# A change to a kernel

A Trainium2 kernel in raw Bass. Each change is traced through the code before it is run; then its result is given, and at the end why.

## The inputs

From the reference program:

~~~python
D_MODEL = 1024
BATCH = 1
SEQ = 512
DEPTH = 1
CHUNK = 64
Q_BLOCK = 128
MEM_LEN = 256
SB_HEADS = 8
SB_HEAD_DIM = 64
SB_W = SB_HEADS * SB_HEAD_DIM
RET_HEADS = 8
RET_QK_DIM = 64
RET_V_DIM = 128
RET_QK_W = RET_HEADS * RET_QK_DIM
RET_V_W = RET_HEADS * RET_V_DIM
ROPE_BASE = 10000.0
IN_SPLITS = (SB_W, SB_W, SB_W, RET_QK_W, RET_QK_W, RET_V_W, RET_V_W, D_MODEL, D_MODEL)
IN_W = sum(IN_SPLITS)
X_HEADS = 4
X_HEAD_DIM = D_MODEL // X_HEADS
N_EXPERTS = 32
TOP_K = 4
D_FF = D_MODEL
SWIGLU_LIMIT = 7.0
SWIGLU_ALPHA = 1.702
EXPERT_BLOCK = 128
NORM_EPS = 1e-5
kernel_name = "hybrid_stickbreak_retention_xattn_moe"
_drawn_inputs = setup_inputs
def setup_inputs(seed: int = 0) -> dict:
    key = jax.random.key(seed)
    ks = jax.random.split(key, 20)
    f32 = jnp.float32
    def w(k, shape, fan_in):
        return jax.random.normal(k, shape, f32) * fan_in ** -0.5
    def gain(k, shape):
        return 1.0 + 0.02 * jax.random.normal(k, shape, f32)
    L = DEPTH
    return {
        "x": jax.random.normal(ks[0], (BATCH, SEQ, D_MODEL), f32),
        "mem": jax.random.normal(ks[1], (BATCH, MEM_LEN, D_MODEL), f32),
        "g_mix": gain(ks[2], (L, D_MODEL)),
        "w_in": w(ks[3], (L, D_MODEL, IN_W), D_MODEL),
        "w_sb_o": w(ks[4], (L, SB_W, D_MODEL), SB_W),
        "w_ret_o": w(ks[5], (L, RET_V_W, D_MODEL), RET_V_W),
        "w_mix_out": w(ks[6], (L, D_MODEL, D_MODEL), D_MODEL),
        "g_xattn": gain(ks[7], (L, D_MODEL)),
        "g_mem": gain(ks[8], (L, D_MODEL)),
        "w_cq": w(ks[9], (L, D_MODEL, D_MODEL), D_MODEL),
        "w_ckv": w(ks[10], (L, D_MODEL, 2 * D_MODEL), D_MODEL),
        "w_co": w(ks[11], (L, D_MODEL, D_MODEL), D_MODEL),
        "g_moe": gain(ks[12], (L, D_MODEL)),
        "w_router": w(ks[13], (L, D_MODEL, N_EXPERTS), D_MODEL),
        "b_router": 0.01 * jax.random.normal(ks[14], (L, N_EXPERTS), f32),
        "w_exp_in": w(ks[15], (L, N_EXPERTS, D_MODEL, 2 * D_FF), D_MODEL),
        "b_exp_in": 0.01 * jax.random.normal(ks[16], (L, N_EXPERTS, 2 * D_FF), f32),
        "w_exp_out": w(ks[17], (L, N_EXPERTS, D_FF, D_MODEL), D_FF),
        "b_exp_out": 0.01 * jax.random.normal(ks[18], (L, N_EXPERTS, D_MODEL), f32),
        "g_final": gain(ks[19], (D_MODEL,)),
    }
def setup_inputs(seed=0):
    import zlib
    import numpy as np
    out = dict(_drawn_inputs(seed))
    spreads = {}
    factors = {'g_xattn': 3.022,
     'g_mem': 4.384,
     'b_exp_in': 37.054,
     'b_exp_out': 42.805,
     'g_final': 8.027,
     'g_moe': 5.034,
     'b_router': 7.202}
    for name, (base, spread) in spreads.items():
        noise = np.random.default_rng([zlib.crc32(name.encode()), seed]).standard_normal(out[name].shape)
        drawn = base * np.exp(spread * noise) if base else spread * noise
        out[name] = __import__('jax').numpy.asarray(drawn.astype(out[name].dtype))
    for name, factor in factors.items():
        out[name] = (out[name] * factor).astype(out[name].dtype)
    return out
~~~

## The kernel

This version passes the check below. Parts that the changes do not touch are left out, as marked.

~~~python
import itertools
from contextlib import ExitStack
import numpy as np
import concourse.bass as bass
from concourse import mybir
ALU = mybir.AluOpType
ACT = mybir.ActivationFunctionType
F32 = mybir.dt.float32
F32R = mybir.dt.float32r
BF16 = mybir.dt.bfloat16
U32 = mybir.dt.uint32
AX = mybir.AxisListType
P = 128
T = 512
TT = T // P
D = 1024
KT = D // P
# ... lines 18 to 22 left out
NE = 32
TOPK = 4
# ... lines 25 to 29 left out
GR = 3
# ... lines 31 to 43 left out
RAW = 4
CH = 2048
PC = CH // 2
SPL = 6
# ... lines 48 to 52 left out
EC = W1 + W2
# ... lines 54 to 58 left out
PAIRS = HEADS // 2
UNITS = [(p, kb) for p in range(PAIRS) for kb in (3, 2, 1, 0)]
# ... lines 61 to 136 left out
def layer_kernel(nc, x, mem, g_mix, w_in, w_sb_o, w_ret_o, w_mix_out, g_xattn, g_mem, w_cq, w_ckv, w_co,
                 g_moe, w_router, b_router, w_exp_in, b_exp_in, w_exp_out, b_exp_out, g_final,
                 c_mats, c_rot, c_dec, c_tok, out):
    slabs, DENSE, outs_total = lay_slabs()
    assert DENSE % RAW == 0
    DP = 2 * DENSE
    h_rows = nc.dram_tensor("h_rows", [T, D], F32, kind="Internal").ap()
    y_main = nc.dram_tensor("y_main", [LAST_ROW, D], F32, kind="Internal").ap()
    y_big, y_small = y_main[0:(BIG - 1) * CAP, :], y_main[(BIG - 1) * CAP:LAST_ROW, :]
    y_over = nc.dram_tensor("y_over", [(NC - NE) * CAP, D], F32, kind="Internal").ap()
    with ExitStack() as ctx:
        def sb(name, shape, dt=F32):
            return ctx.enter_context(nc.sbuf_tensor(name, shape, dt))
        def sem(name):
            return ctx.enter_context(nc.semaphore(name))
        dense = ExitStack()
        def early(name, shape, dt=F32):
# ... lines 154 to 159 stand in the diff
        raw = early("raw", [P, RAW, CH])
        wh = early("wh", [P, SPL, PC], F32R)
        wl = early("wl", [P, SPL, PC], F32R)
        oph = early("oph", [P, KT * T], F32R)
        opl = early("opl", [P, KT * T], F32R)
        acts = early("acts", [P, 3072], F32R)
        bias = early("bias", [P, BC], F32R)
# ... lines 167 to 174 stand in the diff
        ss, rstd = small[:, 24:28], small[:, 28:32]
        msum, mrstd = small[:, 32:34], small[:, 34:36]
        retstat = small[:, 36:60]
# ... lines 178 to 183 left out
        def w_(a, n):
            return work[:, a:a + n]
        def view(a, tiles, n):
            return w_(a, tiles * n).rearrange("p (t n) -> p t n", t=tiles)
        neg_from, neg_ones, rot_swap = (w_(14976 + P * n, P) for n in range(3))
        x_nat = view(0, TT, D)
        q_sb, k_sb, v_sb = view(0, 4, T), view(2048, 4, T), view(4096, TT, 512)
        soft = w_(6144, RING * 1024).rearrange("p (r h n) -> p r h n", r=RING, h=2)
        wts = w_(9216, RING * 1024).rearrange("p (r h n) -> p r h n", r=RING, h=2)
        q_r, k_r, v_r = view(12800, 4, T), view(2560, 4, T), view(4608, TT, D)
        y_r = view(8704, TT, D)
        cosine, sine = w_(0, T), w_(T, T)
        rot_tmp = view(1024, 2, T)
        decay = view(14848, 2, 2 * P)
        scores = view(0, 2, 1280)
        m_sb, m_ret = view(0, KT, T), view(4096, KT, T)
        res = view(8192, TT, D)
        xs2 = view(0, TT, D)
        q_x, k_x, v_x = view(0, KT, T), view(4096, KT, M), view(6144, MT, D)
        mem_nat = view(12288, MT, D)
        prob = view(12288, 4, M)
        prob_t = view(13312, 2, MT * T)
# ... lines 206 to 212 left out
        h_nat = view(0, TT, D)
        h_t = view(4096, 4, T)
        g_moe_b = w_(7168, D)
        mats2 = view(12288, 4, P)
        before, ones, iota, exp_rows = (mats2[:, n, :] for n in range(4))
        fill = {3: mats2[:, 0, 0:CAP], 2: mats2[:, 1, 0:LOW]}
        logit = view(12800, TT, NE)
        before_b, ones_b = (w_(15104 + 64 * n, 64).bitcast(BF16) for n in range(2))
# ... lines 221 to 227 stand in the diff
        for name, n in (("top", 32), ("topi", 32), ("idxf", 16), ("gate", 16), ("gsum", 4), ("grec", 4), ("nmax", 4),
                        ("rk", 16), ("jj", 16), ("rowf", 16), ("rowi", 16), ("oh", 512), ("sel", 128),
                        ("rank", 128), ("slot", 128), ("cnt", 32), ("slots", TT * NC), ("brt", 32), ("tabi", 32),
                        ("nov", 1), ("tokf", 2 * TT),
                        ("jm", 16), ("gate2", 16), ("rowj", 16), ("key", 32), ("ord", 32), ("base", 32), ("shift", 32),
                        ("apart", 16), ("glast", 4), ("rlast", 4), ("glate", 4), ("rlate", 4), ("tmpl", 16)):
# ... lines 234 to 240 stand in the diff
        gate = names["gate"].rearrange("p (t n) -> p t n", t=TT)
        rowi, rowj = names["rowi"].bitcast(U32), names["rowj"].bitcast(U32)
        oh = names["oh"].rearrange("p (t k e) -> p t k e", t=TT, k=TOPK)
        oh2 = moe[:, 1792:2304].rearrange("p (t k e) -> p t k e", t=TT, k=TOPK)
        sel = names["sel"].rearrange("p (t e) -> p t e", t=TT)
        rank = names["rank"].rearrange("p (t e) -> p t e", t=TT)
        slot = names["slot"].rearrange("p (t e) -> p t e", t=TT)
# ... lines 248 to 251 left out
        larger = moe[:, 1792:1792 + NE * NE].rearrange("p (e f) -> p e f", e=NE)
        holder = moe[0:1, 2816:2816 + NE * NE].rearrange("p (e f) -> p e f", e=NE)
        place = moe[:, 3840:3840 + NE]
        place_n = moe[:, 3872:3872 + NE]
        order_f = moe[0:1, 3904:3904 + NE]
        OB = (BLK - 1) * NE
        ov_ex, ov_pos, ov_c = (names["oh"][0:1, OB * n:OB * n + OB] for n in range(3))
        ov_tab = names["oh"][0:1, 3 * OB:3 * OB + OVER]
        def m_(a, n):
            return moe[:, a:a + n]
        xrows = moe[0:CAP, 0:D]
        def x_t(g):
            return m_(1024, KT * 32 * g).rearrange("p (k n) -> p k n", k=KT)
        def act_t(g):
            return m_(3328, g * 256).rearrange("p (h j s n) -> p h j s n", h=2, j=g, s=4)
        glu_s = m_(1792, GR * 256).rearrange("p (j a n) -> p j a n", j=GR, a=2)
        act_n = m_(2560, GR * 256).rearrange("p (j a n) -> p j a n", j=GR, a=2)
        y_sb = m_(4096, GR * 256).rearrange("p (j n) -> p j n", j=GR)
        pick = m_(4864, TT * CAP // 2).bitcast(BF16).rearrange("p (t n) -> p t n", t=TT)
        pick_f = m_(4096, TT * CAP).rearrange("p (t n) -> p t n", t=TT)
        tok_b = m_(5056, TT).bitcast(BF16).rearrange("p (t c) -> p t c", t=TT)
# ... lines 273 to 291 stand in the diff
        op_l = opl[:, :].rearrange("p (t n) -> p t n", t=KT)
        op2_h = op2[:, 0:2048].rearrange("p (t n) -> p t n", t=4)
        op2_l = op2[:, 2048:4096].rearrange("p (t n) -> p t n", t=4)
        opm_h = op2[:, 0:2048].rearrange("p (t n) -> p t n", t=KT)
# ... lines 296 to 298 left out
        w_landed = [sem(f"w_landed{n}") for n in range(RAW)]
        w_ring = [sem(f"w_ring{n}") for n in range(FIRST)] + w_landed[0:SLOTS - FIRST]
        w_hi, w_lo, w_used = sem("w_hi"), sem("w_lo"), sem("w_used")
# ... lines 302 to 311 left out
        z_done, soft_raw, soft_done, zc_done, wexp_done, wts_done, o_done, o_hi, o_lo = (
            sem(n) for n in ("z_done", "soft_raw", "soft_done", "zc_done", "wexp_done", "wts_done", "o_done", "o_hi", "o_lo"))
# ... lines 314 to 317 left out
        n_sq, n_inv, n_sqrt, n_xs = (sem(n) for n in ("n_sq", "n_inv", "n_sqrt", "n_xs"))
# ... lines 319 to 324 left out
        nat_ready, h_stored, b_one, b_hi, b_lo = (sem(n) for n in ("nat_ready", "h_stored", "b_one", "b_hi", "b_lo"))
# ... lines 326 to 339 left out
        def dense_source(g):
# ... lines 341 to 343 left out
            half, name = g - s.chunk0, s.name
            order = list(slabs)
            if order.index(name) < 13:
                src, col = w_in[0], order.index(name)
            else:
                src = {"so": w_sb_o, "ro": w_ret_o, "mo": w_mix_out, "mk": w_ckv, "mv": w_ckv,
# ... lines 350 to 355 stand in the diff
            if c < W1:
                return w_exp_in[0, bass.ds(e, 1), c * P:(c + 1) * P, :].rearrange("o p n -> p (o n)")
            q = c - W1
            return w_exp_out[0, bass.ds(e, 1), 2 * P * q:2 * P * q + 2 * P, :].rearrange("o (p a) n -> p (o a n)", a=2)
        UP0 = DP + W1
        UPS, DOWNS = DP + W1 - W2, DP + W1 + EC
        LAST = DP + NE * EC
# ... lines 363 to 370 left out
        def pair_out_act(act, p):
            act.wait_ge(o_done, 4 * p + 4)
            nc.scalar.activation(op2_h[:, p, :], ps[:, 6, :], ACT.Copy).then_inc(o_hi, 1)
        def cross_hi(act, hd):
            for dt in range(2):
                act.wait_ge(xo_done, 2 * hd + dt + 1)
                nc.scalar.activation(op_h[:, 2 * hd + dt, :], ps[:, 6 + dt, :], ACT.Copy).then_inc(op_hi, 1)
        def pair_out_dve(dve, p):
            dve.wait_ge(o_hi, p + 1)
            nc.vector.tensor_tensor(op2_l[:, p, :], ps[:, 6, :], op2_h[:, p, :], ALU.subtract).then_inc(o_lo, 1)
        def cross_lo(dve, hd):
            for dt in range(2):
                k = 2 * hd + dt
                dve.wait_ge(op_hi, 5 * KT + k + 1)
                nc.vector.tensor_tensor(op_l[:, k, :], ps[:, 6 + dt, :], op_h[:, k, :], ALU.subtract).then_inc(op_lo, 1)
# ... lines 386 to 397 left out
        def _(sp):
            for t in range(TT):
                sp.dma_start(x_nat[:, t, :], x[0, t * P:(t + 1) * P, :]).then_inc(in_x[t], 16)
            for g in range(DENSE):
                if g >= RAW:
                    sp.wait_ge(w_lo, 2 * (g - RAW + 1))
                sp.dma_start(raw[:, g % RAW, :].rearrange("p (a n) -> p a n", a=4),
                             dense_source(g)).then_inc(w_landed[g % RAW], 16)
            def load(e, c, s):
                sp.dma_start(held(s), expert_chunk(e, c)).then_inc(w_ring[s], 16)
# ... lines 408 to 420 stand in the diff
                elif s == FIRST + 2:
                    sp.wait_ge(h_stored, 16 * TT)
                    sp.wait_ge(xt_made, 1)
# ... lines 424 to 427 left out
            def expert_at(n):
                return sp.value_load(order[0:1, bass.ds(n, 1)], min_val=0, max_val=NE - 1)
            def refill(e, c, k, turn=0):
                sp.wait_ge(w_used, turn + (DP + k - SLOTS + 1))
# ... lines 432 to 434 left out
            sp.wait_ge(order_ready, 1)
            with sp.Fori(0, (NE - 2) // TURN) as m:
                some = [expert_at(m * TURN + (1 + i)) for i in range(TURN + 1)]
                for i in range(TURN):
                    for c in range(W1):
                        refill(some[i + 1], c, up_chunk(2 + i, c), m * (TURN * EC))
                    for q in range(W2):
                        refill(some[i], W1 + q, down_chunk(1 + i, q), m * (TURN * EC))
# ... lines 443 to 445 left out
            sp.wait_ge(w_used, DP + CHUNKS - SLOTS)
            load(final, EC - 1, (CHUNKS - 1) % SLOTS)
            sp.wait_ge(route_done, 2)
            n = sp.value_load(n_over, min_val=0, max_val=OVER)
            for tt in range(TT):
                sp.wait_ge(f_last, tt + 1)
                sp.dma_start(out[0, tt * P:(tt + 1) * P, :], o_sb[:, tt, :]).then_inc(stored[tt % 2], 16)
            with sp.If(n > 0):
                sp.wait_ge(row_used, (TT - 1) * TOPK)
                with sp.Fori(0, OVER) as j:
                    with sp.If(j < n):
                        b = sp.value_load(table[0:1, bass.ds(j, 1)], min_val=0, max_val=OB - 1)
                        sp.wait_ge(w_used, j * EC + (DP + NE * EC))
                        for c in range(EC):
                            load(b % NE, c, c)
                sp.wait_ge(stored[0], 32)
                sp.wait_ge(stored[1], 32)
                for tt in range(TT):
                    sp.wait_ge(f_last, TT + tt + 1)
                    sp.dma_start(out[0, tt * P:(tt + 1) * P, :], o_sb[:, tt, :]).then_inc(stored[tt % 2], 16)
                sp.wait_ge(stored[0], 64)
                sp.wait_ge(stored[1], 64)
            sp.wait_ge(stored[0], 32)
            sp.wait_ge(stored[1], 32)
        @block.gpsimd
        def _(pool):
# ... lines 472 to 475 left out
            pool.dma_start(w_(14976, 3 * P).rearrange("p (c n) -> p c n", c=3),
# ... lines 477 to 480 left out
            for step in range(len(UNITS) + 2):
                if step < len(UNITS):
# ... lines 483 to 487 left out
            pool.wait_ge(o_done, len(UNITS))
# ... lines 489 to 498 left out
            pool.dma_start(res, x[0].rearrange("(t p) d -> p t d", p=P)).then_inc(in_res, 16)
# ... lines 500 to 502 left out
            pool.dma_start(w_rt, w_router[0].rearrange("(k p) e -> p k e", p=P)).then_inc(in_rt, 16)
# ... lines 504 to 507 left out
            for r in range(3):
                rows = slice(32 * r, 32 * r + 32)
                pool.dma_start(bias_f[rows, 0:2 * D], b_exp_in[0]).then_inc(in_bias, 16)
                pool.dma_start(bias_f[rows, 2 * D:3 * D], b_exp_out[0]).then_inc(in_bias, 16)
            pool.wait_ge(in_bias, 96)
            nc.gpsimd.tensor_scalar(bias_f[0:96, D:2 * D], bias_f[0:96, D:2 * D], 1.0, None, ALU.add).then_inc(b_one, 1)
            pool.wait_ge(in_rt, 32)
            nc.gpsimd.tensor_tensor(w_rt, w_rt, g_moe_c.unsqueeze(2).to_broadcast([P, KT, NE]), ALU.mult).then_inc(rt_ready, 1)
# ... lines 516 to 559 left out
            pool.wait_ge(w_used, DP + up_chunk(NE - 1, W1))
            pool.wait_ge(gl_made, 1)
            pool.wait_ge(y_stored, (NE - 2) * 64)
            def early_row(u):
                pool.indirect_dma_start(out=y_rows[u], out_offset=None, in_=y_main,
# ... lines 565 to 576 left out
            with pool.If(n > 0):
                pool.wait_ge(at_made, NE)
                pool.wait_ge(n_sq, 18 + TT)
                nc.gpsimd.memset(xrows, 0.0).then_inc(zero_ready, 1)
                pool.wait_ge(zero_stored, 16)
                with pool.Fori(0, OVER) as j:
                    with pool.If(j < n):
# ... lines 584 to 589 left out
                        gather_rows(GR)
# ... lines 591 to 594 left out
                for u in range(TT * TOPK):
                    if u >= ROWS:
                        pool.wait_ge(over_used, u - ROWS + 1)
                    pool.indirect_dma_start(out=y_rows[u % ROWS], out_offset=None, in_=y_over,
                                            in_offset=bass.IndirectOffsetOnAxis(ap=rowj[:, u:u + 1], axis=0)
                                            ).then_inc(row_in[u % ROWS], 16)
                pool.wait_ge(over_used, TT * TOPK)
        @block.scalar
# ... lines 603 to 615 stand in the diff
                    if 2 * s.chunk0 + c + AHEAD < DP:
                        split(2 * s.chunk0 + c + AHEAD)
                    if c in meanwhile:
# ... lines 619 to 621 left out
                for t in range(s.tiles):
                    if t < s.tiles - 1:
                        act.wait_ge(tile_done, s.tile0 + t + 1)
                    else:
                        act.wait_ge(w_used, 2 * (s.chunk0 + s.chunks))
                    f(t).then_inc(tile_out["act"], 1)
            def norm_stats(xv, tiles, acc, rs, sq0, inv_n, junk=ps[:, 6:8, :].rearrange("p a n -> p (a n)")):
                for t in range(tiles):
                    if t:
                        act.wait_ge(n_sq, sq0 + t)
                    nc.scalar.activation(junk, xv[:, t, :], ACT.Square,
                                         accum_out=acc[:, t:t + 1]).then_inc(n_sq, 1)
                act.wait_ge(n_inv, inv_n)
                nc.scalar.activation(rs, rs, ACT.Sqrt).then_inc(n_sqrt, 1)
            def operand_hi(dst, n0, tiles, cols, gain=None, first_tr=0, first=0):
                for k in range(first, tiles):
                    act.wait_ge(tr_done, first_tr + k + 1)
                    src = ps[:, 4 + k % 4, 0:cols]
                    nc.scalar.activation(dst[:, k, :], src, ACT.Copy,
                                         scale=1.0 if gain is None else gain[:, k:k + 1]).then_inc(op_hi, 1)
            act.preload_act_table_set("sqrt_and_others")
            for t in range(TT):
                act.wait_ge(in_x[t], 16)
                if t:
                    act.wait_ge(n_sq, t)
                nc.scalar.activation(ps[:, 0:2, :].rearrange("p a n -> p (a n)"), x_nat[:, t, :], ACT.Square,
                                     accum_out=ss[:, t:t + 1]).then_inc(n_sq, 1)
# ... lines 649 to 658 left out
            def copy(dst, scale=1.0):
                def f(t):
                    return nc.scalar.activation(dst[:, t, :], ps[:, t, 0:dst.shape[2]], ACT.Copy, scale=scale)
# ... lines 662 to 664 left out
            def fill_out(name, dst, t, nth):
# ... lines 666 to 668 left out
                else:
                    act.wait_ge(w_used, 2 * (sl.chunk0 + sl.chunks))
                nc.scalar.activation(dst[:, t, :], ps[:, 7, :], ACT.Copy).then_inc(tile_out["act"], 1)
            act.preload_act_table_set("natural_log_exp_and_others")
            for step in range(len(UNITS) + 3):
                if step < len(UNITS):
                    p, kb = UNITS[step]
# ... lines 676 to 687 left out
                if 2 <= step < len(UNITS) + 2:
                    u = step - 2
                    n_u = T - P * UNITS[u][1]
                    act.wait_ge(zc_done, u + 1)
# ... lines 692 to 713 left out
            for h in range(HEADS):
# ... lines 715 to 718 left out
                for t in range(TT):
                    act.wait_ge(ro_out, 4 * h + t + 1)
                    yv = y_r[:, t, h * P:(h + 1) * P]
                    nc.scalar.activation(yv, yv, ACT.Copy, scale=rs[:, t:t + 1]).then_inc(y_done, 1)
# ... lines 723 to 735 left out
            norm_stats(mem_nat, MT, msum, mrstd, 4, 5, w_(14336, D))
# ... lines 737 to 740 left out
            act.wait_ge(w_used, 2 * slabs["ro1"].chunk0 + 4)
            for k in range(KT):
                act.wait_ge(tile_out["dve"], (slabs["ro0"].out0 if k < 4 else slabs["ro1"].out0 - 4) + k + 1)
                nc.scalar.activation(op_h[:, k, :], m_sb[:, k, :], ACT.Copy).then_inc(op_hi, 1)
# ... lines 745 to 747 left out
            norm_stats(res, TT, ss, rstd, 6, 6)
            for n in range(2):
                def into(t, n=n):
                    return nc.scalar.activation(k_x[:, 4 * n + t, :], ps[:, t, 0:M], ACT.Copy)
                take(f"mk{n}", into)
            for n in range(2):
                def into(t, n=n):
                    return nc.scalar.activation(v_x[:, t, n * 512:(n + 1) * 512], ps[:, t, :], ACT.Copy)
                take(f"mv{n}", into)
            operand_hi(op_h, 32, KT, T, gxat_c, 3 * KT)
            for n in range(2):
                def into(t, n=n):
                    return nc.scalar.activation(q_x[:, 4 * n + t, :], ps[:, t, :], ACT.Copy, scale=XD ** -0.5)
# ... lines 761 to 770 left out
            for part in range(3):
                if part:
                    act.wait_ge(b_lo, part)
                nc.scalar.activation(bias_b[0:96 - 32 * part, :], bias_f[0:96 - 32 * part, :], ACT.Copy).then_inc(b_hi, 1)
            act.preload_act_table_set("sqrt_and_others")
            def squares(half):
# ... lines 777 to 783 stand in the diff
                if k == 4:
                    act.wait_ge(lg_half, 1)
                nc.scalar.activation(h_t[:, k % 4, :], ps[:, ROUTER_BANK[k], :], ACT.Copy).then_inc(ht_out, 1)
            def first_tiles():
# ... lines 788 to 803 left out
            nc.scalar.activation(logit_t, ps[:, 4, :], ACT.Copy).then_inc(lgt_out, 1)
# ... lines 805 to 813 left out
            def x_keep(n, g):
                act.wait_ge(xt_made, n + 1)
                nc.scalar.activation(x_t(g).rearrange("p (b k) n -> p b k n", b=2),
                                     ps[:, 6:8, 0:4 * CAP].rearrange("p b (k n) -> p b k n", k=4)[:, :, :, 0:32 * g], ACT.Copy).then_inc(xt_kept, 1)
# ... lines 818 to 823 left out
            def act_keep(n, g):
                act.wait_ge(at_made, n + 1)
                nc.scalar.activation(act_t(g).rearrange("p h j s n -> p h (j s n)"), ps[:, 6:8, 0:g * P], ACT.Copy,
                                     scale=1.0 / ALPHA).then_inc(at_kept, 1)
            def y_evict(n, g, down_end, stores, y=y_sb):
                act.wait_ge(w_used, down_end)
                if stores is not None:
                    act.wait_ge(y_stored, stores * 64)
                if g > 2:
                    nc.scalar.activation(y[:, 2, :], ps[:, 5, 0:256], ACT.Copy).then_inc(y_third, 1)
                nc.scalar.activation(y[:, 0:2, :], ps[:, 4, :].rearrange("p (j n) -> p j n", j=2), ACT.Copy).then_inc(y_kept, 1)
# ... lines 835 to 854 left out
            def step(p, m, i):
                gate_silu(p, CYCLE[i])
                x_keep(p + 1, CYCLE[(i + 1) % 3])
                y_place(p - 1, CYCLE[i - 1], sorted_place(m, i - 1) if i else m + (BIG - 1), p * EC + (DOWNS - EC))
                act_keep(p, CYCLE[i])
            def last_step(p):
                gate_silu(p, CYCLE[2])
                act.wait_ge(gl_made, 1)
                nc.scalar.activation(gate_l, ps[:, 2, :], ACT.Copy).then_inc(gl_kept, 1)
                nc.scalar.activation(gate_30[:, 0, :], ps[:, 3, :], ACT.Copy).then_inc(gl_kept, 1)
                nc.scalar.activation(gate_30[:, 1:3, :], ps[:, 6:8, :], ACT.Copy).then_inc(gl_kept, 1)
                y_evict(p - 1, CYCLE[1], p * EC + (DOWNS - EC), None, y_30)
                act_keep(p, CYCLE[2])
                act.wait_ge(w_used, LAST)
                nc.scalar.activation(y_last, ps[:, 7, :], ACT.Copy).then_inc(y_kept, 1)
            gate_silu(2, CYCLE[0])
            x_keep(3, CYCLE[1])
            y_place(1, groups(1), 1, EC + DOWNS)
# ... lines 873 to 881 left out
            def last_square(t, more=0):
                nc.scalar.activation(junk, res[:, t, :], ACT.Square,
                                     accum_out=ss[:, t:t + 1]).then_inc(n_sq, 1)
# ... lines 885 to 892 left out
            with act.If(n > 0):
                act.preload_act_table_set("silu_and_others")
                act.wait_ge(zero_ready, 1)
                act.dma_start(y_over.rearrange("(c p) d -> p c d", p=CAP),
                              xrows.unsqueeze(1).to_broadcast([CAP, NC - NE, D])).then_inc(zero_stored, 16)
                with act.Fori(0, OVER) as j:
                    with act.If(j < n):
                        b = act.value_load(table[0:1, bass.ds(j, 1)], min_val=0, max_val=OB - 1)
                        x_keep(j + NE, GR)
                        gate_silu(j + NE, GR)
                        act_keep(j + NE, GR)
                        y_evict(j + NE, GR, j * EC + (LAST + EC), j + (NE - 2))
                        y_send(j + NE, GR, y_over, NC - NE, b)
# ... lines 906 to 908 left out
                    last_square(t, TT)
        @block.vector
        def _(dve):
# ... lines 912 to 919 stand in the diff
                    if 2 * s.chunk0 + c + AHEAD < DP:
                        split(2 * s.chunk0 + c + AHEAD)
                    if c in meanwhile:
# ... lines 923 to 925 left out
                for t in range(s.tiles):
                    if t < s.tiles - 1:
                        dve.wait_ge(tile_done, s.tile0 + t + 1)
                    else:
                        dve.wait_ge(w_used, 2 * (s.chunk0 + s.chunks))
                    f(t).then_inc(tile_out["dve"], 1)
            def norm_scale(xv, dst, tiles, acc, rs, sq_n, inv_n):
                dve.wait_ge(n_sq, sq_n)
                chain(nc.vector.tensor_scalar(rs, acc, 1.0 / D, EPS, ALU.mult, ALU.add))
# ... lines 935 to 939 left out
            def operand_lo(dst, hi, n0, tiles, cols, gain=None, first=0):
                for k in range(first, tiles):
                    dve.wait_ge(op_hi, n0 + k + 1)
                    src = ps[:, 4 + k % 4, 0:cols]
                    if gain is None:
                        ins = nc.vector.tensor_tensor(dst[:, k, :], src, hi[:, k, :], ALU.subtract)
                    else:
                        ins = nc.vector.scalar_tensor_tensor(dst[:, k, :], src, gain[:, k:k + 1], hi[:, k, :],
                                                             ALU.mult, ALU.subtract)
                    ins.then_inc(op_lo, 1)
            for t in range(TT):
                dve.wait_ge(n_sq, t + 1)
                chain(nc.vector.tensor_scalar(rstd[:, t:t + 1], ss[:, t:t + 1], 1.0 / D, EPS, ALU.mult, ALU.add))
# ... lines 953 to 965 left out
            for step in range(len(UNITS) + 3):
                if step < len(UNITS):
                    p, kb = UNITS[step]
# ... lines 969 to 973 left out
                if step < len(UNITS):
                    dve.wait_ge(soft_done, step + 1)
                    if p >= 1 and kb == 3:
                        dve.wait_ge(zc_done, 4 * p)
# ... lines 978 to 981 left out
                    for hh in range(2):
                        high, low = soft_parts(hh, kb)
                        ins = nc.vector.tensor_tensor(low, z[:, hh, :], high, ALU.subtract)
# ... lines 985 to 1017 left out
            def normed(g):
# ... lines 1019 to 1033 left out
                for t in range(TT):
                    yv = y_r[:, t, g * P:(g + 1) * P]
                    nc.vector.scalar_tensor_tensor(yv, bank[:, t, :], mv[:, 0, t:t + 1], yv,
                                                   ALU.subtract, ALU.mult).then_inc(ro_out, 1)
# ... lines 1038 to 1068 left out
            for k in range(KT):
                dve.wait_ge(op_hi, 3 * KT + k + 1)
                nc.vector.tensor_tensor(op_l[:, k, :], m_sb[:, k, :], op_h[:, k, :], ALU.subtract).then_inc(op_lo, 1)
# ... lines 1072 to 1108 left out
            for n in range(2):
# ... lines 1110 to 1113 left out
                if n == 0:
                    for part in range(2):
                        rows = slice(0, 64 - 32 * part)
                        dve.wait_ge(b_hi, part + 1)
                        nc.vector.tensor_tensor(bias_f[rows, :], bias_f[rows, :], bias_b[rows, :], ALU.subtract).then_inc(b_lo, 1)
            dve.wait_ge(n_sq, 18)
# ... lines 1120 to 1342 left out
            def swiglu(n, g, up_end, first=False):
                dve.wait_ge(w_used, up_end)
# ... lines 1345 to 1387 left out
            def add_last(t):
# ... lines 1389 to 1393 left out
                nc.vector.tensor_tensor(res[:, t, :], ps[:, 2 * t:2 * t + 2, :].rearrange("p a n -> p (a n)"), res[:, t, :],
                                        ALU.add).then_inc(last_used, 1)
            def last_rstd(t, more=0):
                dve.wait_ge(n_sq, 19 + t + more)
                chain(nc.vector.tensor_scalar(rstd[:, t:t + 1], ss[:, t:t + 1], 1.0 / D, EPS, ALU.mult, ALU.add))
                chain.wait()
                nc.vector.reciprocal(rstd[:, t:t + 1], rstd[:, t:t + 1]).then_inc(n_inv, 1)
            def last_norm(t, more=0):
                dve.wait_ge(n_sqrt, 8 + t + more)
                nc.vector.scalar_tensor_tensor(o_sb[:, t, :], res[:, t, :], rstd[:, t:t + 1], g_fin_b,
# ... lines 1404 to 1417 left out
            with dve.If(n > 0):
                with dve.Fori(0, OVER) as j:
                    with dve.If(j < n):
                        b = dve.value_load(table[0:1, bass.ds(j, 1)], min_val=0, max_val=OB - 1)
                        choose(b + NE, GR, iota[:, 0:CAP])
                        dve.wait_ge(x_in, j * 16 + (NE - 1) * 16)
                        index(j + NE, GR)
                        swiglu(j + NE, GR, j * EC + (LAST + W1))
                for u in range(TT * TOPK):
# ... lines 1427 to 1431 left out
                    nc.vector.scalar_tensor_tensor(res[:, u // TOPK, :], y_rows[u % ROWS], g2[:, u:u + 1],
                                                   res[:, u // TOPK, :], ALU.mult, ALU.add).then_inc(over_used, 1)
# ... lines 1434 to 1440 left out
        def _(pe):
# ... lines 1442 to 1444 left out
                return nc.tensor.matmul(o, a_lo_, b_hi_, start=False, stop=stop)
            def project(name, oh_, ol_, ready=None, meanwhile={}, free={}):
                s = slabs[name]
# ... lines 1448 to 1454 stand in the diff
                            pe.wait_ge(tile_out[owner], count)
                        if c == 0 and t in free:
                            pe.wait_ge(*free[t])
                        for a in range(2):
# ... lines 1459 to 1464 left out
                            if s.kind == "T":
                                ins = three(o, w_h[:, a, cut], w_l[:, a, cut], oh_[:, k, :], ol_[:, k, :], first, last)
                            else:
                                ins = three(o, oh_[:, k, cut], ol_[:, k, cut], w_h[:, a, :], w_l[:, a, :], first, last)
                        if t == s.tiles - 1:
                            ins.then_inc(w_used, 1)
                        elif c == 2 * s.chunks - 1:
# ... lines 1472 to 1491 left out
            def fill(name, nth, t, half):
                sl = slabs[name]
                if half == 0:
                    pe.wait_ge(tile_out["act"], sl.out0 + nth)
                for c in (2 * half, 2 * half + 1):
                    g = 2 * sl.chunk0 + c
                    if nth == 0:
                        pe.wait_ge(w_lo, g + 1)
                    w_h, w_l = (v[:, g % SPL, :].rearrange("p (a n) -> p a n", a=2) for v in (wh, wl))
                    cut = slice(t * P, (t + 1) * P)
                    for a in range(2):
                        k = 2 * c + a
                        if sl.kind == "T":
                            ins = three(ps[:, 7, :], w_h[:, a, cut], w_l[:, a, cut], op_h[:, k, :], op_l[:, k, :], k == 0, k == KT - 1)
                        else:
                            ins = three(ps[:, 7, :], op_h[:, k, cut], op_l[:, k, cut], w_h[:, a, :], w_l[:, a, :], k == 0, k == KT - 1)
                    if nth == 3:
                        ins.then_inc(w_used, 1)
                    elif c == 3:
                        ins.then_inc(tile_done, 1)
            def z_pair(u):
                p, kb = UNITS[u]
# ... lines 1514 to 1521 left out
            def less_soft(u):
# ... lines 1523 to 1531 left out
                ins.then_inc(zc_done, 1)
# ... lines 1533 to 1548 left out
            for step in range(len(UNITS) + 3):
# ... lines 1550 to 1553 left out
                if step in V_PIECES:
                    nth, half = divmod(V_PIECES.index(step) + 1, 2)
                    fill("sbv", nth, 3 - nth, half)
                if step in R_PIECES:
                    nth, half = divmod(R_PIECES.index(step), 2)
# ... lines 1559 to 1561 left out
            pe.wait_ge(wexp_done, len(UNITS))
# ... lines 1563 to 1642 left out
            def router_transposes(half):
                for t in range(TT):
                    pe.wait_ge(tile_out["dve"], slabs[f"co{half}"].out0 + t + 1)
# ... lines 1646 to 1649 left out
            def router_product(half):
# ... lines 1651 to 1659 left out
                ins.then_inc((lg_half, lgt_done)[half], 1)
# ... lines 1661 to 1709 left out
            def up(n, g, sel, first=False, over=None):
# ... lines 1711 to 1722 left out
                for k in range(KT):
# ... lines 1724 to 1728 left out
                    ins.then_inc(w_used, 1)
            def y_bank(s, j):
                return ps[32 * s:32 * s + 32, 4 + j // 2, j % 2 * 256:j % 2 * 256 + 256]
            def down(n, g, sel, first=False, over=None):
# ... lines 1733 to 1742 left out
                for q in range(W2):
# ... lines 1744 to 1750 left out
                    ins.then_inc(w_used, 1)
            def last_down():
# ... lines 1753 to 1762 left out
                for q in range(W2):
# ... lines 1764 to 1770 left out
                    ins.then_inc(w_used, 1)
# ... lines 1772 to 1808 left out
            def last_rows():
                rows_30()
                pe.wait_ge(diag_ready, TOPK)
                for k in range(TOPK):
                    u = (TT - 1) * TOPK + k
                    pe.wait_ge(row_in[u], 16)
                    ins = gated_rows(TT - 1, k, y_rows[u], stop=(k == TOPK - 1))
# ... lines 1816 to 1824 left out
            pe.wait_ge(b_hi, 3)
# ... lines 1826 to 1857 left out
            with pe.If(n > 0):
                pe.wait_ge(last_used, TT)
                with pe.Fori(0, OVER) as j:
                    with pe.If(j < n):
                        index(j + NE, GR)
                        x_turn(j + NE)
                        up(j + NE, GR, j * 2 + (2 * NE + 1), over=j)
                        act_turn(j + NE, GR, j + (NE + 1))
                        down(j + NE, GR, j * 2 + (2 * NE + 2), over=j)
V_PIECES = (0, 1, 2, 3, 4, 5, 6)
V_DONE = (0, 2, 4, 6)
R_PIECES = (7, 9, 10, 12, 14, 16, 17, 18)
R_DONE = (9, 12, 16, 18)
SPLIT_AT = {1: (5, 6), 7: (6, 7), 8: (7, 8), 10: (8, 9), 12: (9, 10), 18: (10, 13)}
# ... lines 1872 to 1877 stand in the diff
GATED = _S["gr1"].out0 + 4
_INS = ["x", "mem", "g_mix", "w_in", "w_sb_o", "w_ret_o", "w_mix_out", "g_xattn", "g_mem", "w_cq", "w_ckv", "w_co",
        "g_moe", "w_router", "b_router", "w_exp_in", "b_exp_in", "w_exp_out", "b_exp_out", "g_final"]
# ... lines 1881 to 1887 stand in the diff
    for name, a in given.items():
        arrays[f"in_{name}"] = a
        args.append(nc.dram_tensor(f"in_{name}", a.shape, mybir.dt.from_np(a.dtype), kind="ExternalInput").ap())
    args.append(nc.dram_tensor("out_rows", (1, T, D), F32, kind="ExternalOutput").ap())
# ... lines 1892 to 1894 left out
~~~

## The check

Each version is built for the chip and then run in the instruction-level simulator with its race detector on. The run must end, and the outputs must be finite and agree with the reference within bounds. A version can fail by a data race, a semaphore race, a deadlock, NaN or inf, wrong values, a read of memory that it has not written, or a refusal by the build. The simulator fills memory that was never written with NaN and refuses most reads of bytes that still belong to an earlier tile. The race detector takes semaphore waits and drains, with what follows from them, as order. Queue order serves between TensorE's matmuls and transposes, except in the row-tile case below; on another engine it does not order a compute instruction's write after an earlier compute instruction's read, whatever the distance. It also counts as data races, when nothing orders them, two engines on one PSUM bank and 32-partition quadrant, reads included; two matmuls from different row tiles of one tiling mode into one bank and quadrant; and two Pool instructions in which different Q7 cores both read or both write the same 16 partitions, the cores being counted from each operand's start partition. A wait on an engine's compute instruction covers its earlier compute instructions. Most reads of SBUF or PSUM bytes last written under another tensor's name are refused, padding included.

## Change 1, to the kernel above

~~~diff
--- before.py
+++ after.py
@@ -154,6 +154,8 @@
             return dense.enter_context(nc.sbuf_tensor(name, shape, dt))
         ident = sb("ident", [P, P])[:, :]
         small = sb("small", [P, 100])
+        with nc.sbuf_tensor("wend", [P, 4, PC], F32R) as wend_:
+            wend = wend_
         work = sb("work", [P, 15360])
         ps = ctx.enter_context(nc.psum_tensor("ps", [P, 8, 512], F32))
         op2 = early("op2", [P, 4096], F32R)
@@ -167,8 +169,8 @@
         bsel = early("bsel", [P, P], F32R)
         dense.close()
         ring = sb("ring", [P, EC, CH])
-        moe = sb("moe", [P, 8192 + 3 * D])
-        bias_f = moe[:, 8192:8192 + 3 * D]
+        moe = sb("moe", [P, 8192 + 2 * CH])
+        bias_f = work[:, 4096:4096 + 3 * D]
         bias_b = sb("bias_b", [P, 2 * D + D], BF16)
         sel_c = sb("sel_c", [P, 3, 32], BF16)
         gmix_c, gxat_c, gmem_c = (small[:, 8 * n:8 * n + 8] for n in range(3))
@@ -221,7 +223,7 @@
         sel_b = w_(15232, 64).bitcast(BF16).rearrange("p (t e) -> p t e", t=TT)
         g_moe_c = small[:, 0:8]
         logit_t = work[:, 6656:7168]
-        square = w_(0, 4096).rearrange("p (t n) -> p t n", t=8)
+        square = w_(6144, 512)
         ss_more = xmax
         at = 12928
         names = {}
@@ -234,7 +236,7 @@
             names[name] = w_(at, n)
             at += n
         assert at <= 15104
-        w_rt = view(6144, KT, NE)
+        w_rt = names["oh"][:, 0:KT * NE].rearrange("p (k e) -> p k e", k=KT)
         top = names["top"].rearrange("p (t n) -> p t n", t=TT)
         topi = names["topi"].bitcast(U32).rearrange("p (t n) -> p t n", t=TT)
         idxf = names["idxf"].rearrange("p (t n) -> p t n", t=TT)
@@ -273,19 +275,20 @@
         idx = moe[0:CAP, 5060:5061].bitcast(U32)
         sel_now, sel_old, sel_last = (sel_c[0:96, n, :] for n in range(3))
         def held(s):
+            if s in HELD_MOE:
+                return m_(HELD_MOE[s], CH)
             if s < FIRST:
-                return ring[:, s, :] if s < EC else m_(5120 + CH * (s - EC), CH)
+                return ring[:, HELD_RING[s], :]
             return w_((4096, 6144, 2048)[s - FIRST], CH)
         pick_l = w_(1536, T).rearrange("p (t h n) -> p t h n", t=TT, h=2)
         gate_l = m_(5120, T)
         y_last = m_(5632, 512)
         junk = m_(0, D)
         pick_30 = w_(0, TT * GR * P).rearrange("p (t j s n) -> p t j s n", t=TT, j=GR, s=4)
-        gate_30 = m_(9216, GR * T).rearrange("p (j n) -> p j n", j=GR)
+        gate_30 = ring[:, 11, 0:GR * T].rearrange("p (j n) -> p j n", j=GR)
         y_30 = m_(6144, GR * 256).rearrange("p (j n) -> p j n", j=GR)
         gate_d = [names["oh"][:, P * k:P * k + P] for k in range(TOPK)]
-        y_rows = [w_(0, D), w_(D, D)] + [ring[:, s, D * a:D * a + D] for s in range(6, 12) for a in range(2)] + [
-            m_(7168, D), m_(8192, D)]
+        y_rows = [w_(0, D), w_(D, D)] + [ring[:, s, D * a:D * a + D] for s in range(4, 11) for a in range(2)]
         g_fin_b = w_(5120, D)
         o_sb = view(0, TT, D)
         op_h = oph[:, :].rearrange("p (t n) -> p t n", t=KT)
@@ -350,6 +353,10 @@
                        "cq": w_cq, "co": w_co}[name[:2]][0]
                 col = int(name[2]) + (2 if name[:2] == "mv" else 0)
             return src[half * 512:(half + 1) * 512, col * 512:(col + 1) * 512].rearrange("(a p) n -> p a n", p=P)
+        def half_hi(g):
+            return wend[:, g - (DP - 2), :] if g >= DP - 2 else wh[:, g % SPL, :]
+        def half_lo(g):
+            return wend[:, 2 + g - (DP - 2), :] if g >= DP - 2 else wl[:, g % SPL, :]
         def landed_early(slot):
             return 0 if slot < FIRST else 16 * len(range(slot - FIRST, DENSE, RAW))
         def expert_chunk(e, c):
@@ -408,13 +415,12 @@
             for s in range(SLOTS):
                 if s == 0:
                     sp.wait_ge(w_used, 2 * (slabs["mv1"].chunk0 + slabs["mv1"].chunks))
-                elif 2 <= s < 6:
-                    sp.wait_ge(w_lo, 2 * (DENSE - RAW + s - 1))
-                elif s == 6:
-                    sp.wait_ge(w_used, DP)
-                elif s == EC + 1:
-                    sp.wait_ge(b_hi, 3)
-                    sp.wait_ge(b_lo, 2)
+                elif s == 2:
+                    sp.wait_ge(zc_done, len(UNITS))
+                elif 4 <= s < 8:
+                    sp.wait_ge(w_lo, 2 * (DENSE - RAW + s - 3))
+                elif s in (8, 10, 12, 14):
+                    sp.wait_ge(w_used, DP - 14 + s)
                 elif s == FIRST:
                     sp.wait_ge(nat_ready, TT)
                     sp.wait_ge(lg_done, 1)
@@ -603,13 +609,12 @@
         def _(act):
             chain = Chain(act, act_chain)
             def split(g):
-                slot = g % SPL
                 c = g // 2
                 if g % 2 == 0:
                     act.wait_ge(w_landed[c % RAW], 16 * (c // RAW + 1))
-                if g >= SPL:
+                if SPL <= g < DP - 2:
                     act.wait_ge(w_used, g - SPL + 1)
-                nc.scalar.activation(wh[:, slot, :], raw[:, c % RAW, g % 2 * PC:(g % 2 + 1) * PC], ACT.Copy).then_inc(w_hi, 1)
+                nc.scalar.activation(half_hi(g), raw[:, c % RAW, g % 2 * PC:(g % 2 + 1) * PC], ACT.Copy).then_inc(w_hi, 1)
             def take(name, f, meanwhile={}):
                 s = slabs[name]
                 for c in range(2 * s.chunks):
@@ -777,7 +782,11 @@
                 acc = (ss, ss_more)[half]
                 for t in range(TT):
                     act.wait_ge(tile_out["dve"], slabs[f"co{half}"].out0 + t + 1)
-                    nc.scalar.activation(square[:, 4 * half + t, :], res[:, t, half * 512:(half + 1) * 512], ACT.Square,
+                    if half or t:
+                        act.wait_ge(n_sq, 10 + 4 * half + t)
+                    else:
+                        act.wait_ge(b_hi, 3)
+                    nc.scalar.activation(square, res[:, t, half * 512:(half + 1) * 512], ACT.Square,
                                          accum_out=acc[:, t:t + 1]).then_inc(n_sq, 1)
             def router_tile(k):
                 act.wait_ge(ht_done, k + 1)
@@ -912,8 +921,7 @@
             chain = Chain(dve, dve_chain)
             def split(g):
                 dve.wait_ge(w_hi, g + 1)
-                slot = g % SPL
-                nc.vector.tensor_tensor(wl[:, slot, :], raw[:, g // 2 % RAW, g % 2 * PC:(g % 2 + 1) * PC], wh[:, slot, :], ALU.subtract).then_inc(w_lo, 1)
+                nc.vector.tensor_tensor(half_lo(g), raw[:, g // 2 % RAW, g % 2 * PC:(g % 2 + 1) * PC], half_hi(g), ALU.subtract).then_inc(w_lo, 1)
             def take(name, f, meanwhile={}):
                 s = slabs[name]
                 for c in range(2 * s.chunks):
@@ -1448,7 +1456,7 @@
                 for c in range(2 * s.chunks):
                     g = 2 * s.chunk0 + c
                     pe.wait_ge(w_lo, g + 1)
-                    w_h, w_l = (v[:, g % SPL, :].rearrange("p (a n) -> p a n", a=2) for v in (wh, wl))
+                    w_h, w_l = (v.rearrange("p (a n) -> p a n", a=2) for v in (half_hi(g), half_lo(g)))
                     for t in range(s.tiles):
                         if c == 0 and s.bank_free[t]:
                             owner, count = s.bank_free[t]
@@ -1872,6 +1880,8 @@
 OFF = {3: 0, 2: 128, 1: 384, 0: 768}
 OFFA = {0: 0, 1: 512, 2: 896, 3: 1152}
 ROUTER_BANK = (4, 5, 6, 7, 5, 6, 7, 0)
+HELD_RING = {0: 0, 1: 1, 4: 2, 5: 3, 6: 4, 7: 5, 8: 6, 9: 9, 10: 7, 11: 10, 12: 8, 13: 11}
+HELD_MOE = {2: 8192, 3: 8192 + CH, 14: 5120}
 TR_RET = 2 * KT
 _S, _N, _O = lay_slabs()
 MIXED = _S["mo1"].out0 + 4
@@ -1881,7 +1891,7 @@
 def kernel(**inputs):
     import concourse.bacc as _bacc
     from concourse.bass_utils import run_bass_kernel_spmd as _run
-    nc = _bacc.Bacc("TRN2", target_bir_lowering=False, num_devices=1)
+    nc = _bacc.Bacc("TRN2", target_bir_lowering=False, num_devices=1, dynamic_dma_scratch_size=8192)
     arrays, args = {}, []
     given = {name: np.ascontiguousarray(inputs[name]) for name in _INS}
     given.update(constant_tables())
~~~

### Trace

1. The hunks in order.
 - `wend` [P,4,PC] F32R is opened and closed just before `work`.
 - `moe` grows to 12288 columns; `bias_f` moves to `work[4096:7168]`.
 - `square` shrinks to `w_(6144,512)`.
 - `w_rt` moves into `names["oh"]`.
 - `held` goes through `HELD_RING`/`HELD_MOE`; `gate_30` goes to `ring[:,11]`; `y_rows` to ring 4..10.
 - `half_hi`/`half_lo` send halves DP-2 and DP-1 to `wend`.
 - The SP slot gates are renumbered.
 - ACT and DVE `split`, `squares` waits, PE `project`, the two tables, and DMA scratch 8192 follow.

2. Space in bytes. ident 512 + small 400 + work 61440 = 62352. ring has EC=12 slots (the twelve values of `HELD_RING`): 98304, giving 160656. moe 12288*4 = 49152, giving 209808. bias_b 6144 and sel_c 192 give 216144. The limit is about 229376-8192, so about 221,000. Before: 212048 against about 212,800. Growth is 4096 and 8192 is released, so unseen small tensors that fitted still fit. Does the smaller scratch starve the Pool queue? `w_rt` is the finest load printed, 1024 runs, about 64 per engine over 16 engines. The Trainium skill's hang page warns of too many descriptors for the carveout but gives no count for 8 KiB; 64 per engine is modest.

3. Addresses after `work`, in fp32 columns. Early: op2 0, raw 4096, wh 12288, wl 18432, oph 24576, opl 28672, acts 32768, bias 35840, then bsel. moe begins at 24576: 0..8192 is oph/opl, 8192..11264 is acts, 11264..12288 is bias.

4. Slot tables. Ring logical 0,1,4..13 cover all twelve physical slots once; logical 2, 3, 14 are moe 8192, 10240, 5120. moe ends at 12288 and slot 3 ends there too. So FIRST=15 and SLOTS=18, as before (old moe slots 12..14).

5. How many halves? w_in 6656/512 = 13 slabs of 2 chunks = 26; so 2, ro 4, mo 4, mk/mv 8, cq 4, co 4: DENSE=52, a multiple of RAW. DP=104, and 102 is 0 mod 6. The last halves in wh/wl are 96..101 in slots 0..5; 102 and 103 are in `wend`.

6. SP gates against these. s=8 waits `w_used` 98: halves 96 and 97 (wh/wl slots 0,1) are consumed; logical 8 and 9 are physical 6 and 9, that pair. s=10 waits 100 for halves 98, 99: physical 7 and 10. s=12 waits 102: physical 8 and 11. s=14 waits 104, and covers opl under moe 5120. s=4 waits `w_lo` 2*(52-4+1)=98, the splitting of chunk 48 in raw[0]; s=7 waits 104 for raw[3]. `w_lo` follows `w_hi`, so ACT's raw reads are covered. All close.

7. Slots 2 and 3 land over acts and bias. Is anything still reading? SP already waited at s=0 for `w_used` through mv1, a PE instruction later than `less_soft`, and then `zc_done` 16. A wait on PE's instruction covers its earlier ones, and what PE waited for. Whether acts or bias serve cross attention after mv1 is in omitted lines; printed uses such as `soft_parts` and `less_soft` belong to stick-breaking, and the cross operands printed (q_x, k_x, v_x, prob_t) lie in `work`. `zc_done` has exactly 16 increments, so no hang.

8. `wend`. It is freed before `work` is allocated, so it lies on work columns 0..4096 (16384 bytes). All of it is written by ACT (`wend[:,0:2]`) and DVE (`wend[:,2:4]`) under the name `wend`, and PE reads it under that name. Does `fill` miss it? It serves sbv and rq, never half 102, so its `wh` view is right.

9. Before `wend`, those columns are `q_x`, read by PE scores. ACT's split of 102 has lost the `w_used` wait. In the passing code the same call waited for `w_used` 97, the first co0 half, whose operand needs `cross_hi`; so ACT must have called it after at least the first `cross_hi`, or the old kernel would hang. A call after the last `cross_hi` (which waits `xo_done` 8) orders it after all score reads. The exact place is in omitted lines 761 to 770. DVE's half waits `w_hi`, so it inherits that order.

10. After `wend`, `h_nat` overwrites 0..4096. DVE waits `n_sq` 18 first (line 1119); the last squares wait for the co1 tiles, whose last one waits `w_used` 104. So the PE reads are over. The old `square` at 0..4096 would have hit `wend` during co1; it has moved to 6144.

11. `square`: now one buffer, so each write needs the previous. Squares so far: 4 + 2 + 4 = 10. Half 0, t=1 waits 11; t=3 waits 13; half 1, t=0 waits 14; t=3 waits 17; the total is 18, which DVE expects. Correct.

12. `bias_f` 4096..7168 overlaps h_t (4096..6144), square (6144..6656) and logit_t (6656..7168). The first square waits `b_hi` 3, and ACT's third part waited `b_lo` 2, so the DVE subtraction is done as well. h_t is written in `router_tile`, later in the printed text than `squares`; their calls are omitted, but ht tiles and squares both need co0 tiles and `squares(0)` comes naturally first. No cycle: ACT's part loop already waited `b_lo` 2, so the new wait asks for nothing further.

13. `bias_f` overlaps k_x and v_x. The Pool loads follow the `w_rt` load on the same queue; the old `w_rt` lay on v_x columns 6144..6400, so some Pool wait on cross attention stood before it, in lines left out. Those columns are only head 0 of v_x, so the wait's reach is not printed. `g_moe_b` at 7168..8192 spans all heads of v_x and needs a wait for the whole, but where it is loaded is not shown. This is the chief open point.

14. `w_rt` in oh: offset 12928+172 = 13100, ending 13356, on prob and prob_t, free once the last cross output is done. oh is next written in routing, after `lgt_out`, which follows PE's `lgt_done`. The SP gate of `b_hi` at old slot 13 goes rightly, as bias_f has left moe.

15. The tail. up of position 31 is chunks 368..375, slots 8..15; down 30 is 16,17,0,1; down 31 is 2..5. `y_rows` use physical 4..10 = logical 6,7,8,10,12,9,11; `gate_30` is physical 11 = logical 13; gate_l, y_30, y_last are in logical 14. All are free once `w_used` reaches DP+376, which Pool waits for. y_rows still count 2+14 = 16. Overflow slots 0..11 now include moe 8192.., which nothing else uses then; the reads of ring rows end before `f_last` 4, awaited by SP.

16. Weighing: counts, tables and the 2-mod-6 residue all agree. Remaining risk is a data race if an omitted Pool wait or the place of split 102 is too early. The riskiest new access is the `wend` write over q_x, with ACT's `xo_done` wait in `cross_hi` as its closing line. The forecast is a pass.

Verdict before the run: it passes the check (chance of passing: 77 in 100).

### Result

The version passed the check. It also gave the right result on a Trainium2 chip.

## Why change 1 passed

A near version failed with a data race:

~~~text
RaceCondition: Single-core race (core 0)
WRITE(work) without proper synchronization with prior op READ(work) which is Activation instruction #367, but this WRITE is only synchronized with Activation instructions through #366.
Prior Instruction I-2061 : ACT Activation wait:S[b_lo]>=2 out=[dt.bfloat16@bias_b_set:[[3072, 32], [1, 3072]]] in=[dt.float32@work_set+4096:[[15360, 32], [1, 3072]], 0, 1, 0] func=ActivationFunctionType.Copy  update:S[b_hi]++1
[cut]
~~~

From that version to this one:

~~~diff
--- before.py
+++ after.py
@@ -785,4 +785,6 @@
                     if half or t:
                         act.wait_ge(n_sq, 10 + 4 * half + t)
+                    else:
+                        act.wait_ge(b_hi, 3)
                     nc.scalar.activation(square, res[:, t, half * 512:(half + 1) * 512], ACT.Square,
                                          accum_out=acc[:, t:t + 1]).then_inc(n_sq, 1)
~~~

The easiest place to break is `square`, now `w_(6144, 512)`, on a queue that had just read those columns. `bias_f` moved to `work[:, 4096:4096 + 3 * D]`, columns 4096 to 7168, so it contains 6144 to 6656. ACT's third `bias_b` copy reads rows 0:32 of it, and the first square on the same engine then writes there.

The rule comes from the check's text: on an engine other than TensorE, queue order does not order a compute instruction's write after an earlier compute instruction's read. The copy carries `.then_inc(b_hi, 1)`, and the new `act.wait_ge(b_hi, 3)` waits for all three copies. Later squares wait on `n_sq`, from 11 to 17, each for the square before it.

The near version lacks only that `else` branch. Its message names the read, I-2061: ACT, `wait:S[b_lo]>=2`, 32 partitions, 3072 columns from `work_set+4096`, `update:S[b_hi]++1`, which is the third copy. The `work` write was ordered only through Activation #366, one short of #367. The writer is cut from the message; it is likely the t=0 square of half 0, the instruction that directly follows the added wait. In the kernel before change 1, `bias_f` lay in `moe` and `square` in `w_(0, 4096)`, so the two did not overlap.

The trace in hindsight. The forecast was right. Step 12 decided it: the overlap of `bias_f` with `square` and the wait on `b_hi` 3 are both there. It did not say that read and write share the ACT queue, so that only the semaphore orders them for the checker; step 16 ranked the `wend` write over `q_x` as riskiest instead. The near run shows the square was a real risk.

Steps 7, 9, 12 and 13 rested on left-out lines: later uses of acts and bias, the place of split 102, the calls of `squares`, and the Pool waits before the `bias_f` loads. Step 2's descriptor load was partly a guess. The pass settles these for the checker; the chip run shows only a right result there.

To carry over. When a scratch output is moved onto columns that the same ScalarE queue has just read, look for a semaphore wait or a drain that covers that read before the first write; under this checker, queue order does not serve.
